# A change to a kernel

A Trainium2 kernel in raw Bass. Each change is traced through the code before it is run; then its result is given, and at the end why.

## The inputs

From the reference program:

~~~python
D_MODEL = 1024
BATCH = 1
SEQ = 256
DEPTH = 2
EPS = 1e-6
GRID_W = 64
D_MIX = D_MODEL
HEAD_DIM = 64
ATT_HEADS = (D_MIX // 2) // HEAD_DIM
ATT_KV_HEADS = 2
ATT_GROUP = ATT_HEADS // ATT_KV_HEADS
ATT_WIDTH = ATT_HEADS * HEAD_DIM
KV_WIDTH = ATT_KV_HEADS * HEAD_DIM
ATT_SCALE = HEAD_DIM ** -0.5
Q_BLOCK = 128
ROPE_THETA = 10000.0
ROPE_AXIS_DIM = HEAD_DIM // 2
HGRN_WIDTH = D_MIX // 4
HGRN_DK = 64
HGRN_DV = 64
HGRN_HEADS = HGRN_WIDTH // HGRN_DV
HGRN_CHUNK = 16
CONV_WIDTH = D_MIX - ATT_WIDTH - HGRN_WIDTH
CONV_KERNEL = 31
CONV_PAD = (CONV_KERNEL - 1) // 2
D_FF = 4 * D_MODEL
IN_COLS = ATT_WIDTH + 2 * KV_WIDTH + 5 * HGRN_WIDTH + 2 * CONV_WIDTH
N_A_LAYERS = DEPTH // 2
N_B_LAYERS = DEPTH - N_A_LAYERS
DN_ALPHA = (2.0 * DEPTH) ** 0.25
DN_BETA = (8.0 * DEPTH) ** -0.25
LN_EPS = 1e-5
HEAD_NORM_EPS = 1e-6
MIX_WIDTH = D_MODEL
MEM_LEN = 256
MEM_HEADS = 4
MEM_HEAD_DIM = D_MODEL // 16
MEM_WIDTH = MEM_HEADS * MEM_HEAD_DIM
GLA_HEADS = 4
GLA_GATE_RANK = 16
def setup_inputs(seed=0):
    out = dict(first_inputs(seed))
    for name, value in second_inputs(seed + 1).items():
        if name != "x":
            out[name + "_2"] = value
    return out
def setup_inputs(seed=0):
    import zlib
    import numpy as np
    out = dict(_drawn_inputs(seed))
    spreads = {}
    factors = {'q_norm': 5.952,
     'k_norm': 6.797,
     'conv_ln_b': 4.442,
     'a_b_gate_2': 8.0,
     'a_norm_g_2': 21.918}
    for name, (base, spread) in spreads.items():
        noise = np.random.default_rng([zlib.crc32(name.encode()), seed]).standard_normal(out[name].shape)
        drawn = base * np.exp(spread * noise) if base else spread * noise
        out[name] = jnp.asarray(drawn.astype(out[name].dtype))
    for name, factor in factors.items():
        out[name] = (out[name] * factor).astype(out[name].dtype)
    return out
~~~

## The kernel

This version passes the check below. Parts that the changes do not touch are left out, as marked.

~~~python
from contextlib import ExitStack
import numpy as np
import concourse.bass as bass
from concourse import mybir
F32 = mybir.dt.float32
BF16 = mybir.dt.bfloat16
F32R = mybir.dt.float32r
I32 = mybir.dt.int32
U32 = mybir.dt.uint32
ALU = mybir.AluOpType
ACT = mybir.ActivationFunctionType
AX = mybir.AxisListType
P = 128
TOK = 256
TT = TOK // P
D = 1024
KT = D // P
# ... lines 18 to 20 left out
HEAD = 64
# ... lines 22 to 70 left out
for _n, _w in (("ident", 128), ("iota", 128), ("zero", 128), ("blk", 128), ("ones", 128), ("rot", 128),
# ... lines 72 to 86 left out
    def mark(self, ins, s=None, n=1):
        s = self.own if s is None else s
        self.count[s.name] = self.count.get(s.name, 0) + n
        ins.then_inc(s, n)
        return self.count[s.name]
    def step(self, ins, s=None):
        s = self.own if s is None else s
        self.eng.wait_ge(s, self.mark(ins, s))
def build(nc, stream, x_in, mem_in, const_in, par_in, lb_in, par2_in, wg2_in, mask_in, rows_in, sk_in, out):
    ctx = ExitStack()
    with ctx:
        sems = {}
        def sem(name):
            if name not in sems:
                sems[name] = ctx.enter_context(nc.semaphore(name))
            return sems[name]
        cursor = [(nc.sbuf_base + 63) // 64 * 64]
        end = nc.sbuf_usable_end // 64 * 64
        def at(name, shape, dt=F32, off=None):
            size = int(np.prod(shape[1:])) * (2 if dt == BF16 else 4)
            o = cursor[0] if off is None else off
            if off is None:
                cursor[0] += (size + 63) // 64 * 64
            assert o + size <= end, (name, o + size, end)
            return nc.alloc_sbuf_tensor_at(name, list(shape), dt, offset=o)
# ... lines 112 to 117 left out
        CST = at("cst", [P, N_CONST])
        SMALL = at("small", [P, 112])
        X = at("x", [P, TT, D])
        mix0 = cursor[0]
        LBS = at("lbs", [P, 16], off=end - 64)
        PR = at("pr", [P, DEPTH, N_PAR], off=end - 64 - 704)
        LB = at("lb", [P, DEPTH, 2, 2, 2], off=end - 64 - 704 - 64)
# ... lines 125 to 128 left out
        MIXF = at("mixf", [P, KT, TOK], off=cursor[0] - 8192)
# ... lines 130 to 142 left out
        ST = [at("st0", [P, 2, NCH, HEAD]), at("st1", [P, 2, NCH, HEAD], off=mix0)]
        DG = at("dg", [P, 4, P])
        QK = at("qk", [P, 5, TOK])
        VA = at("va", [P, TT, P])
        r1 = cursor[0]
        VX = at("vx", [P, TT, 4, 8, HEAD])
        assert cursor[0] <= top, (cursor[0], top)
# ... lines 150 to 157 stand in the diff
        RB = at("rb", [P, 2, 2 * TOK], off=mix0 + 65536)
        SQ = at("sq", [P, 2 * TOK], off=mix0 + 65536 + 4096)
        XS2 = at("xs2", [P, TT, D], off=mix0 + 65536 + 6144)
        assert mix0 + 65536 + 6144 + 8192 <= top
        def cst(name):
            a, b = CONST[name]
            return CST[:, a:b]
# ... lines 165 to 167 left out
        def flat(t):
            return t.rearrange("p a b -> p (a b)")
# ... lines 170 to 179 left out
        GO2 = at("go2", [P, TT, 768], off=both)
        GSQ = at("gsq", [P, GLA_V], off=both + 6144)
# ... lines 182 to 186 left out
        KTD = at("ktd", [P, 4, TOK], off=cursor[0] - 4096)
        GO = at("go", [P, TT, 768], off=cursor[0] - 4096)
        RG = at("rg", [P, TT, 768], off=cursor[0] + 2048)
        B = at("b", [P, 4, TOK])
        KE = at("ke", [P, 4, TOK])
        SM = at("sm", [P, 4, TOK], off=cursor[0] - 4096)
# ... lines 193 to 200 left out
        EXA = at("exa", [P, 4, TOK], off=both - 8192)
        EXB = at("exb", [P, 4, TOK], off=both - 4096)
# ... lines 203 to 215 left out
        TFX = at("tfx", [P, 2, TT * PH, TOPK, TOPK], BF16, off=topk0)
        QP = at("qp", [P, 2 * PH, TOK])
        CD2 = at("cd2", [P, PH, CANDS], off=cursor[0])
        EQ = at("eq", [P, TT * PH, TOPK, TOPK], BF16, off=cursor[0] + 8192)
        SC = at("sc", [P, TT, 2 * PH, KEYS])
        S2 = at("s2", [P, TT, 2 * PH, KEYS], off=cursor[0])
# ... lines 222 to 240 left out
        IOT = at("iot", [P, TOPK, TOPK], BF16, off=free0)
        PB = at("pb", [P, 2, TOK], off=free0 + 512)
        PF = at("pf", [P, TOK], off=free0 + 512 + 2048)
        assert free0 + 512 + 3072 <= cst0 + 4 * CONST["gscan"][0]
        H = at("h", [P, AHEAD, 512], off=x0)
        STG = at("stg", [P, 2, KEYS, STORE], off=x0 + TABLE_END * slot)
# ... lines 247 to 254 left out
        OB = [at(f"ob{i}", [P, UNIT, KEYS]) for i in range(HOT)]
        OA = [at(f"oa{i}", [P, UNIT, KEYS]) for i in range(HOT)]
        assert cursor[0] <= g0 + 2 * 4 * GB * TOK
        tab = [nc.dram_tensor(f"gate_table{l}", [STORES, KEYS, KEYS * STORE], F32).ap() for l in range(DEPTH)]
        x_scr = nc.dram_tensor("x_scratch", [P, TT, D], F32).ap()
        PS = [ctx.enter_context(nc.psum_tensor(f"lin{i}", [P, 512], F32)) for i in range(4)]
# ... lines 261 to 266 stand in the diff
        hi_ready, lo_ready, hp_used = sem("hi_ready"), sem("lo_ready"), sem("hp_used")
        read_out = [True] * N_HP
        for l in range(DEPTH):
            for i in range(N_DOWN - 4):
                read_out[HP_FIRST[l] + N_IN + N_OUT + N_UP + i] = False
            for i in range(N_DENSE):
# ... lines 273 to 279 left out
        def _(sp):
            sp.dma_start(X[:], mem_in.rearrange("(t p) d -> p t d", p=P)).then_inc(sem("mem_loaded"), 16)
# ... lines 282 to 287 left out
                for i in range(SLOTS):
                    sp.wait_ge(lo_ready, g * SLOTS + (i + 1 - SLOTS))
                    sp.dma_start(RAW[:, i, :], stream[g * SLOTS + i]).then_inc(raw_loaded[i], 16)
            for i in range(SLOTS * rounds, N_HP):
                sp.wait_ge(lo_ready, i + 1 - SLOTS)
                sp.dma_start(RAW[:, i % SLOTS, :], stream[i]).then_inc(raw_loaded[i % SLOTS], 16)
# ... lines 294 to 299 stand in the diff
                act.wait_ge(sem("pt_done"), g + 1)
                a.mark(act.activation(flat(PT[:, g % 2, :, :]), M[2][:], ACT.Copy), sem("pt_ready"))
                panel(n + 1)
                act.wait_ge(sem("pv_done"), g + 1)
                o = part(n)
                a.mark(act.activation(dst(n), M[3][o:o + 64, 0:256], ACT.Copy), sem("o_ready"))
            for n in range(heads):
                g = g0 + n
                act.wait_ge(sem("nb_ready"), g + 1)
                if n >= 2:
                    act.wait_ge(sem("pt_done"), g - 1)
                c = 16 + 8 * (g % 2)
                for qt in range(2):
                    ins = act.activation(PM[:, g % 2, qt, :], M[g % 2][:, 256 * qt:256 * qt + 256], ACT.Exp,
                                         scale=scale, bias=SMALL[:, c + 2 + qt:c + 3 + qt], accum_out=SMALL[:, c + 4 + qt:c + 5 + qt])
                a.mark(ins, sem("exp_ready"))
                if n == 0:
                    panel(0)
                if n >= 1:
                    tail(n - 1)
                between(n)
            tail(heads - 1)
            act.wait_ge(sem("o_ready"), g0 + heads)
        @block.scalar
        def _(act):
            a = Steps(act, sem("act_step"))
            nxt = [0]
            def hi(i, it=0):
# ... lines 328 to 330 left out
                act.activation(HI[i % SLOTS][:], RAW[:, i % SLOTS, :], ACT.Copy).then_inc(hi_ready, 1)
# ... lines 332 to 335 left out
            def xh_evict(inst, gain=None):
                for kp in range(4):
                    act.wait_ge(sem("t_done"), 4 * inst + kp + 1)
                    if gain is None:
                        ins = act.activation(flat(XH[:, 2 * kp:2 * kp + 2, :]), M[kp][:], ACT.Copy)
                    else:
                        act.activation(XH[:, 2 * kp, :], M[kp][:, 0:256], ACT.Copy, scale=gain(2 * kp))
                        ins = act.activation(XH[:, 2 * kp + 1, :], M[kp][:, 256:512], ACT.Copy, scale=gain(2 * kp + 1))
                    a.mark(ins, sem("xh_ready"))
            def rstd(out_, in_, n, eps, signal=None):
                a.step(act.activation(out_, in_, ACT.Ln, scale=1.0 / n, bias=eps))
                a.step(act.activation(out_, out_, ACT.Exp, scale=-0.5), signal)
            def sigmoid(t, signal):
                a.step(act.activation(t, t, ACT.Ln, bias=1.0))
                a.mark(act.activation(t, t, ACT.Exp, scale=-1.0), signal)
            def rms_rows(junk):
                for tt in range(TT):
                    a.step(act.activation(junk[:, tt, :], X[:, tt, :], ACT.Square, accum_out=SMALL[:, tt:tt + 1]))
                rstd(SMALL[:, 2:4], SMALL[:, 0:2], D, EPS, sem("row_rstd"))
# ... lines 355 to 359 left out
            a.step(act.activation(LBS[:, 0:8], LBS[:, 0:8], ACT.Exp), sem("lb_exp"))
# ... lines 361 to 363 left out
            act.dma_start(X[:], x_in.rearrange("(t p) d -> p t d", p=P)).then_inc(sem("x_loaded"), 16)
            for l in range(DEPTH):
# ... lines 366 to 368 left out
                for i in (2 * l, 2 * l + 1):
                    act.wait_ge(hp_used, i + 1)
                    act.activation(KVM[:, 512 * (i % 2):512 * (i % 2) + 512], PS[i % 4][:], ACT.Copy).then_inc(bank_free[i % 4], 1)
# ... lines 372 to 375 left out
            for l in range(DEPTH):
# ... lines 377 to 384 left out
                dst = [VR, Q, (E, 0), (E, 1), GT, AC, EG, None, (QK, 0), (QK, 2)]
                if l == 0:
                    act.wait_ge(sem("kvm_stored"), 16 * DEPTH)
                for u in range(N_IN):
# ... lines 389 to 391 left out
                    b = PS[i % 4]
                    if u == 7:
                        act.activation(QK[:, 4, :], b[:, 0:256], ACT.Copy)
                        ins = act.activation(flat(VA[:]), b[:, 256:512], ACT.Copy)
                    elif u in (2, 3):
                        ins = act.activation(E[:, u - 2, :], b[:], ACT.Exp, scale=-1.0)
                    elif u == 6:
                        ins = act.activation(EG[:], b[:], ACT.Exp, scale=-1.0)
                    elif u >= 8:
                        ins = act.activation(flat(QK[:, 2 * u - 16:2 * u - 14, :]), b[:], ACT.Copy)
                    else:
                        ins = act.activation(flat(VR[:]) if u == 0 else dst[u][:], b[:], ACT.Copy)
# ... lines 404 to 407 left out
                    if u == 3:
                        act.wait_ge(sem("vt_done"), l + 1)
                        a.mark(act.activation(VT[:], M[0][:], ACT.Copy), sem("vt_ready"))
                hi_to(h0 + N_IN + N_OUT)
                for n in range(2 * CONV_K):
# ... lines 413 to 415 left out
                    a.mark(act.activation(DG[:, n % 4, :], cst("ident"), ACT.Copy, scale=par(l, "cw", n)), sem("diag_ready"))
                for d in range(2):
                    act.wait_ge(sem("kt_done"), 2 * l + d + 1)
                    a.step(act.activation(XX[:, 1 - d, :], M[2 - d][:], ACT.Copy), sem("kr_ready"))
                for j in range(3):
                    n = 512 if j < 2 else 256
                    act.wait_ge(sem("qss_done"), 3 * l + j + 1)
                    rstd(flat(QK3[:])[:, 512 * j:512 * j + n], M[1 + j][:, 0:n], HEAD, EPS, sem("qrs_ready"))
                act.wait_ge(sem("cvar_done"), l + 1)
                rstd(XX[:, 1, 0:256], PS[1][:, 256:512], 256, EPS, sem("crs_ready"))
                act.wait_ge(sem("hss_done"), l + 1)
                rstd(TB[:], PS[2][:], HEAD, EPS)
                a.step(act.activation(SCN[:], GT[:], ACT.Exp, scale=-1.0))
                sigmoid(SCN[:], sem("hrs_ready"))
                def conv_silu(n):
                    if n == 3:
                        act.wait_ge(sem("cy_ready"), l + 1)
                        a.step(act.activation(EG[:], AC[:], ACT.Exp, scale=-1.0))
                        sigmoid(EG[:], sem("ceg_ready"))
# ... lines 435 to 442 stand in the diff
                for u in range(4):
                    evicted(act, h1 - 4 + u)
                rms_rows(XS2)
                hi_to(h1 + 3)
                xh_evict(2 + 2 * l, lambda k: par(l, "norm_mlp", k))
                with act.Fori(0, N_UP // 4) as it:
                    for u in range(4):
# ... lines 450 to 452 left out
                        act.activation(RB[:, u % 2, :], PS[(h1 + u) % 4][:], ACT.Relu).then_inc(bank_free[(h1 + u) % 4], 1)
# ... lines 454 to 458 left out
            for l in range(DEPTH):
# ... lines 460 to 467 left out
                if l > 0:
                    for u in range(N_SHARED):
# ... lines 470 to 472 left out
                        b = PS[i % 4]
                        if u < 3:
                            ins = act.activation(flat(KD[:, 2 * u:2 * u + 2, :]), b[:], ACT.Copy)
                        else:
                            ins = act.activation(VD[:, :, 256 * (u - 3):256 * (u - 2)], b[:].rearrange("p (t n) -> p t n", t=2), ACT.Copy)
                        ins.then_inc(bank_free[i % 4], 1)
                def mixing_panel(u):
# ... lines 480 to 482 left out
                    b = PS[i % 4]
                    if l == 0 and u >= 5:
                        t, j = (GV, u - 5) if u < 8 else (GR, u - 8)
                        ins = act.activation(t[:, :, 256 * j:256 * j + 256], b[:].rearrange("p (t n) -> p t n", t=2), ACT.Copy)
                    else:
                        t = (QM if u == 4 else GQ[:, 2 * u:2 * u + 2, :] if u < 2 else GK[:, 2 * u - 4:2 * u - 2, :]) if l == 0 \
                            else QM if u == 0 else QD[:, 2 * u - 2:2 * u, :]
                        ins = act.activation(flat(t[:] if t is QM else t), b[:], ACT.Copy)
                    ins.then_inc(bank_free[i % 4], 1)
                k96 = slice(0, GLA_K)
                if l == 0:
# ... lines 494 to 497 left out
                    for h in range(4):
                        ins = act.activation(EXA[k96, h, :], M[h // 2][k96, 256 * (h % 2):256 * (h % 2) + 256], ACT.Abs, bias=P2[k96, h:h + 1])
                    a.step(ins)
                    a.step(act.activation(flat(EXB[k96]), flat(EXA[k96]), ACT.Exp, scale=-1.0))
                    a.step(act.activation(flat(EXA[k96]), flat(EXB[k96]), ACT.Ln, bias=1.0), sem("lsig_ready"))
                    mixing_panel(4)
                    act.wait_ge(sem("cum_ready"), 1)
                    a.mark(act.activation(flat(EXA[k96]), flat(B[k96]), ACT.Exp, scale=1.0 / 16))
                    a.mark(act.activation(flat(EXB[k96]), flat(B[k96]), ACT.Exp, scale=-1.0 / 16))
                    a.mark(act.activation(flat(KE[k96]), flat(KE[k96]), ACT.Exp, scale=1.0 / 16))
                    a.step(act.activation(BL[k96], B[k96].rearrange("p h (n c) -> p (h n) c", c=GLA_C)[:, :, GLA_C - 1], ACT.Exp, scale=1.0 / 16), sem("gexp_ready"))
# ... lines 509 to 512 left out
                attention_act(act, a, 16 + 4 * l, MEM_H, HEAD ** -0.5, lambda n: MIX2[64 * (n % 2):64 * (n % 2) + 64, 6 + n // 2, :],
# ... lines 514 to 516 left out
                def mix_high(a0, a1):
                    a.mark(act.activation(flat(XH[:, a0:a1, :]), flat(MIX2[:, a0:a1, :]), ACT.Copy), sem(f"mix_high{l}"))
                if l == 0:
# ... lines 520 to 522 left out
                    for tt in range(TT):
                        ins = act.activation(KER[:, tt, :], M[2 + tt][:, 0:384], ACT.Copy)
                    a.step(ins, sem("ker_ready"))
                    a.step(act.activation(flat(RG[:]), flat(GR[:]), ACT.Exp, scale=-1.0))
                    sigmoid(flat(RG[:]), sem("rsig_ready"))
                    for ch in range(4):
                        rows = slice(64 * (ch % 2), 64 * (ch % 2) + 64)
# ... lines 530 to 537 left out
                    rstd(SMALL[:, 48:56], SMALL[:, 48:56], GLA_V, EPS, sem("grs_ready"))
# ... lines 539 to 543 left out
                else:
                    def slot_out(sl):
                        act.wait_ge(sem("dpt_done"), sl + 1)
                        a.mark(act.activation(flat(PTD[:]), M[2][:], ACT.Copy), sem("dpt_ready"))
# ... lines 548 to 550 left out
                        a.mark(act.activation(MIX2[:, sl, :], M[3][:, 0:256], ACT.Copy), sem("do_ready"))
                    for n in range(2 * SLOT_H):
                        act.wait_ge(sem("dnb_ready"), n + 1)
                        c = 48 + 2 * (n % 2)
                        a.mark(act.activation(S3[:, n % 2, :], S3[:, n % 2, :], ACT.Exp, scale=KEYS ** -0.5, bias=SMALL[:, c:c + 1],
                                              accum_out=SMALL[:, c + 1:c + 2]), sem("dexp_ready"))
# ... lines 557 to 568 left out
                rstd(SMALL[:, 60:62], SMALL[:, 56:60].rearrange("p (t k) -> p t k", k=2)[:, :, 1], 1, LN_EPS, sem("ln_rstd"))
                def head_scores(h):
                    act.wait_ge(sem("keysc_done"), PH * l + h + 1)
                    a.mark(act.activation(SC[:, :, 2 * h:2 * h + 2, :], M[h % 4][:].rearrange("p (t s k) -> p t s k", t=TT, s=2), ACT.Copy), sem("keysc_ready"))
                act.wait_ge(sem("x_ready"), 2 * l + 2)
                act.dma_start(x_scr, X[:]).then_inc(sem("x_spilled"), 16)
# ... lines 575 to 577 left out
                for u in range(N_WQ):
# ... lines 579 to 581 left out
                    act.activation(flat(QP[:, 2 * u:2 * u + 2, :]), PS[i % 4][:], ACT.Copy).then_inc(bank_free[i % 4], 1)
# ... lines 583 to 587 left out
                def gelu(s):
# ... lines 589 to 594 left out
                    act.activation(H[:, s % AHEAD, :], PS[s % 4][:], ACT.Gelu).then_inc(sem("ge_ready"), 1)
                def act_high(s):
# ... lines 597 to 599 left out
                    act.activation(AH[s % 2][:], H[:, s % AHEAD, :], ACT.Copy).then_inc(sem("ah_ready"), 1)
                def table_copy(k):
# ... lines 602 to 605 left out
                    act.activation(STG[:, g % 2, :, c:c + UNIT],
                                   M[k % 4][:].rearrange("p (t b) -> p b t", b=KEYS), ACT.Copy).then_inc(sem("table_ready"), 1)
# ... lines 608 to 611 left out
                for s in range(AHEAD):
# ... lines 613 to 617 left out
                    if 1 <= s < 5:
                        side, tt = divmod(s - 1, 2)
                        act.wait_ge(sem("tf_ready"), l + 1)
                        a.mark(act.activation(TFX[:, side, PH * tt:PH * tt + PH, :, :],
                                              TF[:, tt].rearrange("p (h s) k -> p h s k", s=2)[:, :, side, :].unsqueeze(3).to_broadcast([P, PH, TOPK, TOPK]),
                                              ACT.Copy), sem("tfx_ready"))
                    if s == 6:
                        act.wait_ge(sem("gx_shifted"), l + 1)
                        a.step(act.activation(flat(GX[:]), flat(GX[:]), ACT.Exp), sem("gx_ready"))
                    if s == TABLE_AT - 2:
                        act.wait_ge(sem("selt_done"), l + 1)
                        a.mark(act.activation(flat(PB[:]), M[0][:], ACT.Copy))
                        a.step(act.activation(PF[:], M[1][:, 0:256], ACT.Copy), sem("pf_ready"))
                    if s == AHEAD - 3:
                        act_high(0)
                for s in range(PAIRS):
# ... lines 634 to 640 left out
                        gelu(AHEAD + s)
                    if s == PAIRS - 16:
                        act.wait_ge(sem("al_ready"), s00 + s)
                        act.dma_start(X[:], x_scr).then_inc(sem("x_back"), 16)
                        act.dma_start(ROWS[:], rows_in[2 * l + 1].partition_broadcast(P)).then_inc(sem("x_back"), 16)
                nxt[0] = d0 + N_DENSE
# ... lines 647 to 652 stand in the diff
                c = 16 + 8 * (g % 2)
                dve.wait_ge(sem("sc_done"), g + 1)
                v.step(dve.tensor_reduce(SMALL[:, c:c + 2], M[g % 2][:].rearrange("p (q k) -> p q k", q=2), AX.X, ALU.max))
                v.step(dve.tensor_scalar(SMALL[:, c + 2:c + 4], SMALL[:, c:c + 2], -scale, None, ALU.mult), sem("nb_ready"))
            def head_scale(n):
                g = g0 + n
                c = 16 + 8 * (g % 2)
                dve.wait_ge(sem("exp_ready"), g + 1)
                v.step(dve.reciprocal(SMALL[:, c + 6:c + 8], SMALL[:, c + 4:c + 6]))
                for qt in range(2):
                    ins = dve.tensor_scalar(PM[:, g % 2, qt, :], PM[:, g % 2, qt, :], SMALL[:, c + 6 + qt:c + 7 + qt], None, ALU.mult)
                v.step(ins, sem("sm_ready"))
            head_max(0)
            for n in range(heads):
                if n + 1 < heads:
                    head_max(n + 1)
                head_scale(n)
                between(n)
        @block.vector
        def _(dve):
# ... lines 673 to 692 left out
            def norm_rows(dst, inst):
                dve.wait_ge(sem("row_rstd"), inst)
                for tt in range(TT):
                    ins = dve.tensor_scalar(dst[:, tt, :], X[:, tt, :], SMALL[:, 2 + tt:3 + tt], None, ALU.mult)
                v.mark(ins, sem("rows_ready"))
            def residual(h):
                for u in range(4):
# ... lines 700 to 703 left out
                    xv = X[:, tt, 512 * n:512 * n + 512]
                    dve.tensor_tensor(xv, xv, PS[(h + u) % 4][:], ALU.add).then_inc(bank_free[(h + u) % 4], 1)
# ... lines 706 to 713 left out
            v.step(dve.reciprocal(LBS[:, 8:12], LBS[:, 8:12]))
# ... lines 715 to 726 left out
            for l in range(DEPTH):
# ... lines 728 to 734 left out
                for d in range(2):
                    for ht in range(2):
                        c = slice(256 * ht, 256 * ht + 256)
# ... lines 738 to 794 left out
                for d in range(2):
# ... lines 796 to 798 left out
                    v.mark(dve.tensor_tensor(v16(E[:, 0, :]), f, cst(keep).unsqueeze(1).to_broadcast(bc), ALU.mult))
                    v.step(dve.tensor_tensor(v16(E[:, 1, :]), f, cst(edge).unsqueeze(1).to_broadcast(bc), ALU.mult))
# ... lines 801 to 814 left out
                for d in range(2):
# ... lines 816 to 830 left out
                    v.step(dve.memset(SMALL[:, 41:42], 0.0), sem("state_ready"))
                for i in (7, 8, 9):
                    evicted(dve, h0 + i)
                v.step(dve.tensor_tensor(flat(QK2[:]), flat(QK[:]), flat(QK[:]), ALU.mult), sem("qsq_ready"))
                dve.wait_ge(sem("csum_done"), l + 1)
                for ct in range(2):
                    c = slice(256 * ct, 256 * ct + 256)
                    v.step(dve.scalar_tensor_tensor(out=W[:, c], in0=PS[1][:, 0:256], scalar=-1.0 / 256, in1=AC[:, c], op0=ALU.mult, op1=ALU.add))
                    v.step(dve.tensor_tensor(EG[:, c], W[:, c], W[:, c], ALU.mult), sem("csq_ready"))
                dve.wait_ge(sem("qrs_ready"), 3 * l + 3)
                v.mark(dve.scalar_tensor_tensor(out=flat(QK2[:, 0:4, :]), in0=flat(QK[:, 0:4, :]), scalar=par(l, "qg"), in1=flat(QK3[:, 0:4, :]),
                                                op0=ALU.mult, op1=ALU.mult))
                v.step(dve.scalar_tensor_tensor(out=QK2[:, 4, :], in0=QK[:, 4, :], scalar=par(l, "kg"), in1=QK3[:, 4, :],
                                                op0=ALU.mult, op1=ALU.mult), sem("qn_ready"))
                v.step(dve.tensor_tensor(QK3[:], QK2[:], cst("cos").unsqueeze(1).to_broadcast([P, 5, TOK]), ALU.mult))
# ... lines 846 to 848 left out
                for j in range(3):
                    n = 2 if j < 2 else 1
                    dve.wait_ge(sem("rot_done"), 3 * l + j + 1)
                    v.step(dve.tensor_tensor(QK[:, 2 * j:2 * j + n, :], M[1 + j][:, 0:256 * n].rearrange("p (a t) -> p a t", t=TOK),
                                             cst("sin").unsqueeze(1).to_broadcast([P, n, TOK]), ALU.mult))
                v.step(dve.tensor_tensor(flat(QK[:]), flat(QK[:]), flat(QK3[:]), ALU.add), sem("qk_ready"))
                def mix_low(a, b, n):
                    dve.wait_ge(sem("mixh_ready"), n)
                    v.step(dve.tensor_tensor(flat(XL[:, a:b, :]), flat(MIXF[:, a:b, :]), flat(XH[:, a:b, :].bitcast(F32)), ALU.subtract), sem("mixl_ready"))
                def other_outputs(n):
                    if n == 1:
                        dve.wait_ge(sem("hrs_ready"), l + 1)
                        v.step(dve.tensor_tensor(SCN[:], SCN[:], GT[:], ALU.mult))
                        for ht in range(2):
                            c = slice(256 * ht, 256 * ht + 256)
                            v.step(dve.scalar_tensor_tensor(out=ACC[:, c], in0=ACC[:, c], scalar=par(l, "ng", ht), in1=TB[:, c],
                                                            op0=ALU.mult, op1=ALU.mult))
                        v.step(dve.tensor_tensor(flat(MIXF[:, 4:6, :]), ACC[:], SCN[:], ALU.mult))
                    elif n == 2:
                        dve.wait_ge(sem("crs_ready"), l + 1)
                        for ct in range(2):
                            c = slice(256 * ct, 256 * ct + 256)
# ... lines 871 to 874 left out
                                v.step(ins)
                            else:
                                v.step(ins, sem("cy_ready"))
                    elif n == 5:
                        dve.wait_ge(sem("ceg_ready"), l + 1)
                        v.step(dve.tensor_tensor(flat(MIXF[:, 6:8, :]), AC[:], EG[:], ALU.mult), sem("mix_ready"))
# ... lines 881 to 887 stand in the diff
                norm_rows(XS2, 2 * l + 2)
                xl_evict(2 + 2 * l, lambda k: par(l, "norm_mlp", k))
                lo_to(h1 + 3)
                with dve.Fori(0, N_UP // 4) as it:
                    for u in range(4):
                        lo(h1 + u + 3, it)
# ... lines 894 to 904 left out
            STATS = SMALL[:, 64:112].rearrange("p (t c k) -> p t c k", t=TT, k=6)
            def layer_norm(n, chunks):
                for tt in range(TT):
                    ins = dve.bn_aggr(SMALL[:, 56 + 2 * tt:58 + 2 * tt], STATS[:, tt, 0:chunks, :])
                v.step(ins, sem("ln_var"))
                for tt in range(TT):
                    ins = dve.scalar_tensor_tensor(out=X[:, tt, :], in0=X[:, tt, :], scalar=SMALL[:, 56 + 2 * tt:57 + 2 * tt], in1=ROWS[:, 0, :],
# ... lines 912 to 914 left out
                for tt in range(TT):
                    ins = dve.scalar_tensor_tensor(out=X[:, tt, :], in0=X[:, tt, :], scalar=SMALL[:, 60 + tt:61 + tt], in1=ROWS[:, 1, :],
# ... lines 917 to 932 left out
            k96 = slice(0, GLA_K)
            v.mark(dve.memset(SMALL[:, 43:44], 0.0), sem("x_ready"))
            for l in range(DEPTH):
# ... lines 936 to 938 left out
                if l == 0:
# ... lines 940 to 945 left out
                    v.step(dve.tensor_copy(flat(SM[:]).rearrange("p (n c) -> p n c", c=GLA_C), cst("gscan").unsqueeze(1).to_broadcast([P, 16, GLA_C])))
# ... lines 947 to 960 left out
                attention_dve(dve, v, 16 + 4 * l, MEM_H, HEAD ** -0.5, PM2, between=lambda n: lo_to(p0 + 4 + n))
# ... lines 962 to 964 left out
                if l == 0:
# ... lines 966 to 968 left out
                    cm = cst("causal").unsqueeze(1).to_broadcast([P, 8, GLA_C])
# ... lines 970 to 990 left out
                    v.step(dve.tensor_tensor(go, go, SMALL[:, 48:56].unsqueeze(2).to_broadcast([P, 8, GLA_V]), ALU.mult), sem("gon_ready"))
                else:
                    dve.wait_ge(sem("mix_loaded1"), 48)
                    def slot_max(n):
# ... lines 995 to 1001 left out
                        v.step(dve.tensor_scalar(SMALL[:, c:c + 1], SMALL[:, 52:53], -KEYS ** -0.5, None, ALU.mult), sem("dnb_ready"))
                    def slot_sum(n):
# ... lines 1004 to 1011 left out
                        v.step(dve.tensor_scalar(o, S3[:, n % 2, 0:256], SMALL[:, 53:54], None, ALU.mult), sem("dsm_ready"))
# ... lines 1013 to 1021 left out
                if l == 0:
                    for kt in range(6):
                        if kt % 2 == 0:
                            dve.wait_ge(sem("mix_high0"), kt // 2 + 2)
# ... lines 1026 to 1032 left out
                v.step(dve.memset(SMALL[:, 46:47], 0.0), sem("mix2l_ready"))
                w0 = s0 + N_MIX2[l] + N_OUT
                lo_to(w0)
                for u in range(4):
# ... lines 1037 to 1042 left out
                    dve.scalar_tensor_tensor(out=xv, in0=xv, scalar=DN_ALPHA, in1=PS[i % 4][:], op0=ALU.mult, op1=ALU.add).then_inc(bank_free[i % 4], 1)
# ... lines 1044 to 1151 left out
                for tt in range(TT):
                    for n in range(2):
                        dve.wait_ge(sem("dve_step"), count - 3 + 2 * tt + n)
                        ins = dve.bn_stats(STATS[:, tt, n, :], X[:, tt, 512 * n:512 * n + 512])
                v.step(ins)
                layer_norm(2 * l + 2, 2)
            v.step(dve.memset(SMALL[:, 45:46], 0.0), sem("x_final"))
        @block.gpsimd
        def _(pool):
            p = Steps(pool, sem("pool_step"))
            pool.wait_ge(sem("cst_loaded"), 48)
            for l in range(DEPTH):
# ... lines 1164 to 1166 left out
                for tt in range(TT):
                    for h in range(4):
                        ins = pool.tensor_tensor(VX[:, tt, h, :, :], VR[:, tt, 64 * h:64 * h + 64].unsqueeze(1).to_broadcast([P, 8, HEAD]),
                                                 cst("chunkmask").unsqueeze(2).to_broadcast([P, 8, HEAD]), ALU.mult)
# ... lines 1171 to 1186 left out
        def _(pe):
            def transposes(inst, src, ready):
                ready()
                for kp in range(4):
                    for j in range(2):
                        for tt in range(TT):
                            k = 2 * kp + j
                            ins = pe.transpose(M[kp][:, 256 * j + P * tt:256 * j + P * tt + P], src[:, tt, P * k:P * k + P], cst("ident"))
                    ins.then_inc(sem("t_done"), 1)
            def three(out_, ah, al, bh, bl, first, last, **kw):
                pe.matmul(out_, ah, bh, start=first, stop=False, **kw)
                pe.matmul(out_, ah, bl, start=False, stop=False, **kw)
                return pe.matmul(out_, al, bh, start=False, stop=last, **kw)
# ... lines 1200 to 1203 left out
            def half(i, modes, it=0, hh=XH, hl=XL, k0=0, first=True, last=True, between=lambda c: None, inst=None):
# ... lines 1205 to 1208 left out
                s, b = i % SLOTS, PS[i % 4]
# ... lines 1210 to 1216 left out
                else:
                    for c, mode in enumerate(modes):
                        if c == 1:
                            between(0)
                        n = slice(P * c, P * c + P)
# ... lines 1222 to 1231 left out
                between(1)
            def wide(i, i0, n, hh, hl, k0, first, last):
                pe.wait_ge(lo_ready, i + 1)
                wh, wl = (t[i % SLOTS][:].rearrange("p (k n) -> p k n", k=KT // 2) for t in (HI, LO))
                for tt in range(TT):
                    j = i0 + 2 * n + tt
                    if first and reads_before(j) > 0:
                        pe.wait_ge(bank_free[j % 4], reads_before(j))
                    for k in range(KT // 2):
# ... lines 1241 to 1246 stand in the diff
                    if n >= 2:
                        pe.wait_ge(sem("exp_ready"), g - 1)
                    for qt in range(2):
                        ins = pe.matmul(M[g % 2][:, 256 * qt:256 * qt + 256], q(n)[:, P * qt:P * qt + P], k(n), start=True, stop=True)
                    ins.then_inc(sem("sc_done"), 1)
                scores(0)
                scores(1)
                panel(0)
                for n in range(heads):
                    g = g0 + n
                    pe.wait_ge(sem("sm_ready"), g + 1)
                    if n >= 1:
                        pe.wait_ge(sem("pt_ready"), g)
                    for kt in range(2):
                        for qt in range(2):
                            ins = pe.transpose(M[2][:, 256 * kt + P * qt:256 * kt + P * qt + P], PM[:, g % 2, qt, P * kt:P * kt + P], cst("ident"))
                    ins.then_inc(sem("pt_done"), 1)
                    if n + 2 < heads:
                        scores(n + 2)
                    panel(n + 1)
                    pe.wait_ge(sem("pt_ready"), g + 1)
                    if n >= 1:
                        pe.wait_ge(sem("o_ready"), g)
                    o = part(n)
                    for kt in range(2):
                        ins = pe.matmul(M[3][o:o + 64, 0:256], val(n, kt), PT[:, g % 2, kt, :], start=(kt == 0), stop=(kt == 1))
                    ins.then_inc(sem("pv_done"), 1)
            pe.wait_ge(sem("cst_loaded"), 48)
            transposes(0, X, lambda: pe.wait_ge(sem("mem_loaded"), 16))
            for i in range(N_MEM):
                half(i, "cc" if i % 2 == 0 else "rr", inst=0 if i == 0 else None)
            for l in range(DEPTH):
                h0 = HP_FIRST[l]
                transposes(1 + 2 * l, XS, lambda: pe.wait_ge(sem("rows_ready"), 2 * l + 1))
                def lag(n):
                    d, g = divmod(n, CHUNK)
                    here = slice(g, 16) if d == 0 else slice(0, 16 - g)
                    pe.wait_ge(sem("lagx_ready"), 2 * CHUNK * l + n + 1)
                    pe.matmul(v16(M[n % 2][:])[:, :, here], cst("blk"), v16(XX[:, n % 2, :])[:, :, here], start=True, stop=True)\
# ... lines 1286 to 1294 left out
                for ht in range(2):
                    for tt in range(TT):
                        ins = pe.transpose(M[0][:, 256 * ht + P * tt:256 * ht + P * tt + P], VR[:, tt, P * ht:P * ht + P], cst("ident"))
# ... lines 1298 to 1301 left out
                for u in range(6, N_IN):
                    half(h0 + u, "cr" if u == 7 else "cc", between=lambda c: lag(2 * (u - 6) + c))
# ... lines 1304 to 1312 left out
                for d, ke in enumerate((XX[:, 0, :], TB[:])):
                    pe.wait_ge(sem("ke_ready"), 2 * l + d + 1)
                    for tt in range(TT):
                        for ht in range(2):
                            ins = pe.transpose(M[2 - d][:, 256 * tt + P * ht:256 * tt + P * ht + P], ke[:, 256 * ht + P * tt:256 * ht + P * tt + P], cst("ident"))
# ... lines 1318 to 1328 left out
                def from_states(d):
                    pe.wait_ge(sem("state_ready"), 2 * l + d + 1)
                    for ht in range(2):
                        for ch in range(NCH):
                            for j in range(2):
                                o = slice(64 * j, 64 * j + 64)
# ... lines 1335 to 1339 left out
                def over_channels(ready, src, c0, done):
                    pe.wait_ge(sem(ready), 2 * (l + 1))
                    for ct in range(2):
                        ins = pe.matmul(PS[1][:, c0:c0 + 256], cst("ones"), src[:, 256 * ct:256 * ct + 256], start=(ct == 0), stop=(ct == 1))
                    ins.then_inc(sem(done), 1)
                def over_heads(ready, lhs, done):
                    pe.wait_ge(sem(ready), l + 1)
                    for j in range(3):
                        n = 512 if j < 2 else 256
                        pe.matmul(M[1 + j][:, 0:n], cst(lhs), flat(QK2[:])[:, 512 * j:512 * j + n], start=True, stop=True).then_inc(sem(done), 1)
# ... lines 1350 to 1357 left out
                over_channels("cy0_ready", AC, 0, "csum_done")
                from_states(0)
                over_heads("qsq_ready", "blk", "qss_done")
                over_channels("csq_ready", EG, 256, "cvar_done")
                from_states(1)
                over_heads("qn_ready", "rot", "rot_done")
# ... lines 1364 to 1372 stand in the diff
                        pe.wait_ge(sem("mixl_ready"), 2 * l + 2)
                    wide(h0 + N_IN + u, h0 + N_IN, u % 2, XH, XL, 4 - 4 * (u // 2), u < 2, u >= 2)
                h1 = h0 + N_IN + N_OUT
                transposes(2 + 2 * l, XS2, lambda: pe.wait_ge(sem("rows_ready"), 2 * l + 2))
                with pe.Fori(0, N_UP // 4) as it:
                    for u in range(4):
# ... lines 1379 to 1383 left out
            k96 = slice(0, GLA_K)
            for l in range(DEPTH):
                s0 = HP_SECOND[l]
                transposes(5 + 2 * l, X, lambda: pe.wait_ge(sem("x_ready"), 2 * l + 1))
# ... lines 1388 to 1409 left out
                attention_pe(16 + 4 * l, MEM_H, lambda n: QM[64 * (n % 2):64 * (n % 2) + 64, n // 2, :],
                             lambda n: KVL[64 * (n % 2):64 * (n % 2) + 64, 256 * (n // 2):256 * (n // 2) + 256],
                             lambda n, kt: KVL[:, 512 + 256 * kt + 64 * n:512 + 256 * kt + 64 * n + 64], lambda n: 64 * (n % 2), PM2, PT2,
                             panel=lambda n: mixing_panel(p0 + n))
                p1 = p0 + MEM_H + 1
                pe.wait_ge(sem("o_ready"), 16 + MEM_H * (l + 1))
                if l == 0:
# ... lines 1417 to 1419 left out
                    for tt in range(TT):
                        for h in range(4):
                            ins = pe.transpose(M[2 + tt][:, GLA_K * h:GLA_K * h + GLA_K], KE[k96, h, P * tt:P * tt + P], cst("ident")[k96, k96])
                    ins.then_inc(sem("ket_done"), 1)
                    for h in range(4):
                        for ch in range(4):
                            c = slice(GLA_C * ch, GLA_C * ch + GLA_C)
# ... lines 1427 to 1431 left out
                    def chunk_keys_values(ch):
                        r, tt = slice(64 * (ch % 2), 64 * (ch % 2) + 64), ch // 2
# ... lines 1434 to 1438 left out
                    for ch in range(4):
                        r, tt = slice(64 * (ch % 2), 64 * (ch % 2) + 64), ch // 2
# ... lines 1441 to 1454 left out
                    for kt in range(6):
                        for tt in range(TT):
                            c = 256 * (kt % 2) + P * tt
                            ins = pe.transpose(M[kt // 2][:, c:c + P], GO2[:, tt, P * kt:P * kt + P], cst("ident"))
                    ins.then_inc(sem("got_done"), 1)
                else:
                    def slot_scores(n):
                        if n >= 1:
                            pe.wait_ge(sem("dsc_read"), n)
                        sl, qt = divmod(n, 2)
# ... lines 1465 to 1496 left out
                transposes(6 + 2 * l, X, lambda: pe.wait_ge(sem("x_ready"), 2 * l + 2))
# ... lines 1498 to 1612 left out
    at = np.concatenate([[0], np.cumsum(sizes)])
# ... lines 1614 to 1695 left out
~~~

## The check

Each version is built for the chip and then run in the instruction-level simulator with its race detector on. The run must end, and the outputs must be finite and agree with the reference within bounds. A version can fail by a data race, a semaphore race, a deadlock, NaN or inf, wrong values, a read of memory that it has not written, or a refusal by the build. The simulator fills memory that was never written with NaN and refuses most reads of bytes that still belong to an earlier tile.

## Change 1, to the kernel above

~~~diff
--- before.py
+++ after.py
@@ -150,8 +150,8 @@
         XS = at("xs", [P, TT, D], off=r1)
         QK2 = at("qk2", [P, 5, TOK], off=r1)
         QK3 = at("qk3", [P, 5, TOK], off=r1 + 5 * TOK * 4)
-        PM = at("pm", [P, 2, 2, TOK], off=r1)
-        PT = at("pt", [P, 2, 2, TOK], off=r1 + 4096)
+        PM = at("pm", [P, 3, 2, TOK], off=r1)
+        PT = at("pt", [P, 2, 2, TOK], off=r1 + 6144)
         KVM = at("kvm", [P, 1024], off=mix0)
         HH = at("hh", [P, 32, TOK], F32R, off=mix0)
         HL = at("hl", [P, 32, TOK], F32R, off=mix0 + 32768)
@@ -261,6 +261,7 @@
         M = [ctx.enter_context(nc.psum_tensor(f"m{i}", [P, 512], F32)) for i in range(4)]
         UB = [PS[0:4], [M[1], M[2], M[3], PS[0]]]
         UC = [[M[0], M[1]], [PS[0], PS[1]]]
+        SB, TB2, OB2 = [M[0], M[1], PS[0], PS[3]], [PS[1], M[2]], [PS[2], M[3]]
         mem_scr = nc.dram_tensor("mem_kv_scratch", [DEPTH, P, 1024], F32).ap()
         raw_loaded = [sem(f"raw_loaded{i}") for i in range(SLOTS)]
         bank_free = [sem(f"bank_free{i}") for i in range(4)]
@@ -294,6 +295,36 @@
             sp.wait_ge(sem("x_final"), 1)
             sp.dma_start(out.rearrange("(t p) d -> p t d", p=P), X[:]).then_inc(sem("out_stored"), 16)
             sp.wait_ge(sem("out_stored"), 16)
+        def eight_heads_act(act, a, l, between):
+            def exps(n):
+                g = 8 * l + n
+                c = 16 + 8 * (n % 4)
+                act.wait_ge(sem("nb_ready"), g + 1)
+                if n >= 3:
+                    act.wait_ge(sem("pt_done"), g - 2)
+                for qt in range(2):
+                    ins = act.activation(PM[:, n % 3, qt, :], SB[n % 4][:, 256 * qt:256 * qt + 256], ACT.Exp, scale=HEAD ** -0.5,
+                                         bias=SMALL[:, c + 2 + qt:c + 3 + qt], accum_out=SMALL[:, c + 4 + qt:c + 5 + qt])
+                a.mark(ins, sem("exp_ready"))
+            def out_(n):
+                act.wait_ge(sem("pv_done"), 8 * l + n + 1)
+                o = 64 * (n // 4)
+                a.mark(act.activation(MIXF[o:o + 64, n % 4, :], OB2[n % 2][o:o + 64, 0:256], ACT.Copy), sem("o_ready"))
+            exps(0)
+            exps(1)
+            for n in range(8):
+                g = 8 * l + n
+                act.wait_ge(sem("pt_done"), g + 1)
+                if n >= 2:
+                    act.wait_ge(sem("pv_done"), g - 1)
+                a.mark(act.activation(flat(PT[:, n % 2, :, :]), TB2[n % 2][:], ACT.Copy), sem("pt_ready"))
+                if n + 2 < 8:
+                    exps(n + 2)
+                if n >= 1:
+                    out_(n - 1)
+                between(n)
+            out_(7)
+            act.wait_ge(sem("o_ready"), 8 * l + 8)
         def attention_act(act, a, g0, heads, scale, dst, part, PM=PM, PT=PT, between=lambda n: None, panel=lambda n: None):
             def tail(n):
                 g = g0 + n
@@ -435,8 +466,7 @@
                     elif n == 6:
                         act.wait_ge(sem("mix_ready"), l + 1)
                         a.mark(act.activation(flat(XH[:, 4:8, :]), flat(MIXF[:, 4:8, :]), ACT.Copy), sem("mixh_ready"))
-                attention_act(act, a, 8 * l, 8, HEAD ** -0.5, lambda n: MIXF[64 * (n // 4):64 * (n // 4) + 64, n % 4, :],
-                              lambda n: 64 * (n // 4), between=conv_silu)
+                eight_heads_act(act, a, l, conv_silu)
                 a.step(act.activation(flat(XH[:, 0:4, :]), flat(MIXF[:, 0:4, :]), ACT.Copy), sem("mixh_ready"))
                 h1 = h0 + N_IN + N_OUT
                 hi_to(h1 + 2)
@@ -647,6 +677,27 @@
                 hi_to(d0 + N_DENSE + 2)
                 act.wait_ge(sem("ln_var"), 2 * l + 2)
                 rstd(SMALL[:, 60:62], SMALL[:, 56:60].rearrange("p (t k) -> p t k", k=2)[:, :, 1], 1, LN_EPS, sem("ln_rstd"))
+        def eight_heads_dve(dve, v, l, between):
+            scale = HEAD ** -0.5
+            def head_max(n):
+                c = 16 + 8 * (n % 4)
+                dve.wait_ge(sem("sc_done"), 8 * l + n + 1)
+                v.step(dve.tensor_reduce(SMALL[:, c:c + 2], SB[n % 4][:].rearrange("p (q k) -> p q k", q=2), AX.X, ALU.max))
+                v.step(dve.tensor_scalar(SMALL[:, c + 2:c + 4], SMALL[:, c:c + 2], -scale, None, ALU.mult), sem("nb_ready"))
+            def head_scale(n):
+                c = 16 + 8 * (n % 4)
+                dve.wait_ge(sem("exp_ready"), 8 * l + n + 1)
+                v.step(dve.reciprocal(SMALL[:, c + 6:c + 8], SMALL[:, c + 4:c + 6]))
+                for qt in range(2):
+                    ins = dve.tensor_scalar(PM[:, n % 3, qt, :], PM[:, n % 3, qt, :], SMALL[:, c + 6 + qt:c + 7 + qt], None, ALU.mult)
+                v.step(ins, sem("sm_ready"))
+            for n in range(3):
+                head_max(n)
+            for n in range(8):
+                head_scale(n)
+                if n + 3 < 8:
+                    head_max(n + 3)
+                between(n)
         def attention_dve(dve, v, g0, heads, scale, PM=PM, between=lambda n: None):
             def head_max(n):
                 g = g0 + n
@@ -881,7 +932,7 @@
                     elif n == 7:
                         mix_low(4, 8, 2 * l + 1)
                 lo_to(h0 + N_IN + N_OUT)
-                attention_dve(dve, v, 8 * l, 8, HEAD ** -0.5, between=other_outputs)
+                eight_heads_dve(dve, v, l, other_outputs)
                 mix_low(0, 4, 2 * l + 2)
                 residual(h0 + N_IN)
                 h1 = h0 + N_IN + N_OUT
@@ -1241,6 +1292,41 @@
                         ins = three(PS[j % 4][:], hh[:, k0 + k, P * tt:P * tt + P], hl[:, k0 + k, P * tt:P * tt + P], wh[:, k, :], wl[:, k, :],
                                     first and k == 0, last and k == KT // 2 - 1, skip_group_check=True)
                 ins.then_inc(hp_used, 1)
+            def eight_heads_pe(l):
+                def scores(n):
+                    part, g = slice(64 * (n // 4), 64 * (n // 4) + 64), 8 * l + n
+                    if n >= 4:
+                        pe.wait_ge(sem("exp_ready"), g - 3)
+                    for qt in range(2):
+                        ins = pe.matmul(SB[n % 4][:, 256 * qt:256 * qt + 256], QK[part, n % 4, P * qt:P * qt + P], QK[part, 4, :], start=True, stop=True)
+                    ins.then_inc(sem("sc_done"), 1)
+                def turn(n):
+                    g = 8 * l + n
+                    pe.wait_ge(sem("sm_ready"), g + 1)
+                    if n >= 2:
+                        pe.wait_ge(sem("pt_ready"), g - 1)
+                    for kt in range(2):
+                        for qt in range(2):
+                            ins = pe.transpose(TB2[n % 2][:, 256 * kt + P * qt:256 * kt + P * qt + P], PM[:, n % 3, qt, P * kt:P * kt + P], cst("ident"))
+                    ins.then_inc(sem("pt_done"), 1)
+                for n in range(3):
+                    scores(n)
+                pe.wait_ge(sem("crs_ready"), l + 1)
+                pe.wait_ge(sem("hrs_ready"), l + 1)
+                turn(0)
+                for n in range(8):
+                    g, o = 8 * l + n, 64 * (n // 4)
+                    if n + 1 < 8:
+                        turn(n + 1)
+                    if n + 3 < 8:
+                        scores(n + 3)
+                    pe.wait_ge(sem("pt_ready"), g + 1)
+                    if n >= 2:
+                        pe.wait_ge(sem("o_ready"), g - 1)
+                    for kt in range(2):
+                        ins = pe.matmul(OB2[n % 2][o:o + 64, 0:256], VA[:, kt, o:o + 64], PT[:, n % 2, kt, :], start=(kt == 0), stop=(kt == 1))
+                    ins.then_inc(sem("pv_done"), 1)
+                pe.wait_ge(sem("o_ready"), 8 * l + 7)
             def attention_pe(g0, heads, q, k, val, part, PM=PM, PT=PT, panel=lambda n: None):
                 def scores(n):
                     g = g0 + n
@@ -1364,9 +1450,7 @@
                 pe.wait_ge(sem("hsq_ready"), l + 1)
                 pe.matmul(PS[2][:], cst("blk"), XX[:, 0, :], start=True, stop=True).then_inc(sem("hss_done"), 1)
                 pe.wait_ge(sem("qk_ready"), l + 1)
-                attention_pe(8 * l, 8, lambda n: QK[64 * (n // 4):64 * (n // 4) + 64, n % 4, :],
-                             lambda n: QK[64 * (n // 4):64 * (n // 4) + 64, 4, :],
-                             lambda n, kt: VA[:, kt, 64 * (n // 4):64 * (n // 4) + 64], lambda n: 64 * (n // 4))
+                eight_heads_pe(l)
                 pe.wait_ge(sem("mixl_ready"), 2 * l + 1)
                 for u in range(N_OUT):
                     if u == 2:
~~~

### Trace

1. The diff, hunk by hunk.
 - Line 150: PM grows from two head slots to three, and PT moves from r1+4096 to r1+6144.
 - Line 261: names SB = M0, M1, PS0, PS3; TB2 = PS1, M2; OB2 = PS2, M3.
 - Line 294: new ACT routine `eight_heads_act`; PM slot n%3, SB n%4, SMALL columns 16+8*(n%4), waits on `nb_ready`, `pt_done`, `pv_done`.
 - Line 435: ACT calls it instead of `attention_act`.
 - Line 647: new DVE routine `eight_heads_dve`; waits on `sc_done` and `exp_ready`, signals `nb_ready` and `sm_ready`.
 - Line 881: DVE calls it.
 - Line 1241: new PE routine `eight_heads_pe`, with added waits on `crs_ready`, `hrs_ready` and a final `o_ready`.
 - Line 1364: PE calls it.

2. Space at r1. PM is 3*2*256*4 = 6144 bytes, so r1..r1+6144; PT is 4096 bytes, so r1+6144..r1+10240. VX starts at r1 and takes 2*4*8*64*4 = 16384 bytes, so both fit under it. QK2 holds r1..r1+5120 and QK3 r1+5120..r1+10240. Could PM or PT overwrite live QK2 or QK3? The last printed read of QK3 is the add that signals `qk_ready`, and QK2 is read by the `rot` matmuls, whose `rot_done` DVE waits for before that add. PE waits `qk_ready` before the scores, and ACT's first exp waits `nb_ready`, which follows `sc_done`. The overlap is closed by that chain.

3. SMALL. The last column set is c = 40, so 40..47. DVE's memset of column 41 for `state_ready` is a `v.step`, completed earlier on the same engine. Columns 43, 45 and 46 are written by signalling memsets in later phases. Uses of 32..39 in omitted lines cannot be judged; nothing printed conflicts.

4. PSUM at the start. Scores 0, 1, 2 write M0, M1, PS0. M1's rot products are read by DVE before `qk_ready`. `turn(0)` writes PS1, whose columns 256:512 ACT reads in `rstd(XX[:, 1, 0:256], PS[1][:, 256:512], ...)`; the added wait `crs_ready, l + 1` covers that. PS2 is read by ACT for `rstd(TB[:], PS[2][:], ...)`, before the `hrs_ready` increment that the other added wait needs. Each rises once per layer, so l + 1 is the right value. Some readers of PS0 and M0 are in omitted lines; no printed access contradicts the order.

5. PSUM at the end. `wide` next writes PS banks. Does `pe.wait_ge(sem("o_ready"), 8 * l + 7)` cover them? It means out_(6) is complete, the last reader of PS2. PS3's last use is head 7: ACT's exp read precedes `sm_ready` 8l+8, which `turn(7)` waits for. PS1's last read is the copy for head 6, covered by `pt_ready` 8l+7. M3 may still be read by out_(7), but `wide` does not write M3. This end is ordered.

6. Operands. Scores put matching 64-partition slices of QK on both sides; OB2 outputs start at partition 0 or 64. GPSIMD is not used on PSUM, and ACT and DVE write fp32 to SBUF. Nothing illegal appears.

7. Now the waits as a whole, for l = 0, starting with PE's queue:
 - `for n in range(3): scores(n)` raises `sc_done` to 3; `if n >= 4` keeps these from waiting on `exp_ready`.
 - `crs_ready` and `hrs_ready` >= 1 come from ACT work placed before its attention call.
 - `turn(0)` waits `sm_ready` >= 1.
 - Loop n = 0: `if n + 1 < 8: turn(n + 1)` runs `turn(1)`, which waits `sm_ready` >= 2.
 - Only after that comes `if n + 3 < 8: scores(n + 3)`, that is scores(3), which would raise `sc_done` to 4.

8. DVE's queue for l = 0:
 - head_max(0), (1), (2) wait `sc_done` >= 1, 2, 3. All are met; `nb_ready` reaches 3.
 - Loop n = 0: head_scale(0) waits `exp_ready` >= 1, then raises `sm_ready` to 1.
 - Still n = 0: `if n + 3 < 8: head_max(n + 3)` runs head_max(3), which waits `sc_done` >= 8*0 + 3 + 1 = 4.
 - Only then `between(0)` and, at n = 1, head_scale(1), the one that raises `sm_ready` to 2.

9. ACT's queue: exps(0) and exps(1) wait `nb_ready` 1 and 2, and raise `exp_ready` to 2. At n = 0 it waits `pt_done` >= 1, met after turn(0), copies TB2[0] and raises `pt_ready` to 1. Then exps(2) waits `nb_ready` 3, which holds, giving `exp_ready` 3. At n = 1 it waits `pt_done` >= 2, which needs turn(1). ACT stops there without having helped either side.

10. Is the circle real? PE stands at turn(1) with `sm_ready` = 1 and needs 2. The only producer in this phase is head_scale, and head_scale(1) lies behind head_max(3) on DVE. DVE stands at head_max(3) with `sc_done` = 3 and needs 4; scores(3) lies behind turn(1) on PE. Can either queue step past its wait? The Trainium skill's PSUM page says VectorE queues are strict FIFO, and the TensorE page limits that engine's reordering to pulling LDWEIGHTS ahead, with MATMULs in program order. Neither matmuls nor the explicit waits are bypassed.

11. Could another increment fill the gap? Printed increments of `sc_done` are in `scores` of the two PE routines, and the memory attention is in a later loop of the same queue. `sm_ready` is signalled by head_scale in the two DVE routines, likewise later. In the first layer both semaphores start at 0, so no leftover count exists. Nothing about timing enters: each wait depends on the instruction queued behind the other.

12. Forecast. Memory and bank checks show no printed fault, apart from omitted lines. The cross wait between turn(1) and head_max(3) is met on every schedule in layer 0, during head 1, before any output is stored. The run should stop with PE, DVE and ACT all waiting.

Verdict before the run: it deadlocks (chance of passing: 3 in 100).

### Result

The version deadlocked.

~~~text
DeadlockException: Deadlock detected!
simulate(): machine quiescent with 32 timeline(s) still parked — deadlock:
  core 0 I-20418: parked on SemWait { wait: SyncWait { sync_type: semaphore, id: 109, ant_name: Some("lo_ready"), wait_mode: sem_ge_reg, wait_value: None, wait_reg: Some("SP_tmp_206") }, receive_overhead_ns: 0 }
  core 0 I-4344: parked on SemWait { wait: SyncWait { sync_type: semaphore, id: 209, ant_name: Some("sc_done"), wait_mode: sem_ge_imm, wait_value: Some(4), wait_reg: None }, receive_overhead_ns: 7 }
  core 0 I-545: parked on SemWait { wait: SyncWait { sync_type: semaphore, id: 138, ant_name: Some("pt_done"), wait_mode: sem_ge_imm, wait_value: Some(2), wait_reg: None }, receive_overhead_ns: 8 }
  core 0 I-8541: parked on SemWait { wait: SyncWait { sync_type: semaphore, id: 106, ant_name: Some("bank_free2"), wait_mode: sem_ge_imm, wait_value: Some(10), wait_reg: None }, receive_overhead_ns: 8 }
  core 0 I-9816: parked on SemWait { wait: SyncWait { sync_type: semaphore, id: 210, ant_name: Some("sm_ready"), wait_mode: sem_ge_imm, wait_value: Some(2), wait_reg: None }, receive_overhead_ns: 29 }
[cut]
~~~

## Trying a fix

Steps 7 to 10 found it: I-4344 is DVE's head_max(3), `sc_done` 4; I-9816 is PE's turn(1), `sm_ready` 2; I-545 is ACT, `pt_done` 2. The message is cut. PE must issue scores(n + 3) before turn(n + 1), matching DVE's order.

~~~diff
--- before.py
+++ after.py
@@ -1317,8 +1317,8 @@
                 for n in range(8):
                     g, o = 8 * l + n, 64 * (n // 4)
+                    if n + 3 < 8:
+                        scores(n + 3)
                     if n + 1 < 8:
                         turn(n + 1)
-                    if n + 3 < 8:
-                        scores(n + 3)
                     pe.wait_ge(sem("pt_ready"), g + 1)
                     if n >= 2:
~~~

scores(3) now follows turn(0), so `sc_done` reaches 4 and DVE goes on to head_scale(1). For later heads, scores(n + 3) needs only `exp_ready` of head n - 1, which ACT raises earlier; no circle remains. The bank reuse waits keep their counts. What remains is risk from left-out lines: earlier readers of M0, PS0 and PS3, or other uses of SMALL columns 32 to 47. A pass is likelier than not. Chance of passing: 80 in 100.

The patched version passed the check.

The run confirms that with `scores(n + 3)` issued before `turn(n + 1)` both layers' eight-head phases end and the outputs agree; the patched version was not run on a chip. The patch cures the fault. It swaps two issues and adds no wait; `turn(n + 1)` now stands behind `scores(n + 3)`, the scores two heads on from its own, as long as there is such a head, and the three PM slots and the extra banks stay. The forecast's risk over left-out lines did not show in this run.

## Why change 1 failed

The rule comes from the code: a wait whose only increment is queued behind a wait that itself depends on the first never ends. Before the change, `attention_pe` issued `scores(n + 2)` ahead of its next wait on `sm_ready`, so `attention_dve` could run one `head_max` ahead. A chip would hang too (not run there): each queue stops at its wait, and the Trainium skill's page on debugging hangs lists unsatisfiable semaphore waits as a cause.

The trace in hindsight. The forecast was right. Steps 7 and 8 decided it by running the first trip of both queues, and step 9 foresaw where ACT would stop. Step 11, that no other increment fills the gap, agrees with the stop. Steps 3 and 4 left some readers of SMALL, PS0 and M0 to omitted lines; the failing run stops too early to settle all of those, while the patched version, which keeps the same buffers and banks, ran clean in the simulator.

To carry over. When a software pipeline across engines is deepened, write each queue's waits and increments in order, from the first loop trip to one in which every guarded wait is taken, and check that no wait needs an increment that is queued behind a wait which depends on it. Moving a step in one of the queues can break such a circle.
